# A change to a kernel

A Trainium2 kernel in raw Bass. Each change is traced through the code before it is run; then its result is given, and at the end why.

## The inputs

From the reference program:

~~~python
D_MODEL = 1024
BATCH = 1
SEQ = 512
DEPTH = 1
GRID_W = 64
CTX_LEN = 256
EPS = 1e-6
NA_HEADS = 8
HEAD_DIM = 64
NA_WIDTH = NA_HEADS * HEAD_DIM
NA_ROWS = 8
NA_COLS = 16
ROPE_THETA = 10000.0
SSD_HEADS = 8
SSD_HEAD_DIM = 64
SSD_WIDTH = SSD_HEADS * SSD_HEAD_DIM
SSD_GROUPS = 2
SSD_STATE = 128
SSD_CONV = 3
SSD_CHUNK = 128
GN = SSD_GROUPS * SSD_STATE
XBC_WIDTH = SSD_WIDTH + 2 * GN
MIX_WIDTH = NA_WIDTH + SSD_WIDTH
IN_WIDTH = 3 * NA_WIDTH + SSD_WIDTH + XBC_WIDTH + 2 * SSD_HEADS
D_FF = 2816
FFN_CONV = 3
N_MIXERS = 2
ATT_Q_HEADS = 16
ATT_KV_HEADS = 4
ATT_GROUP = ATT_Q_HEADS // ATT_KV_HEADS
ATT_HEAD_DIM = 64
WINDOW = 128
ATT_BLOCK = 128
REL_BUCKETS = 32
REL_MAX_DIST = 128
RET_HEADS = 4
RET_QK_DIM = D_MODEL // RET_HEADS
RET_V_DIM = 2 * RET_QK_DIM
RET_CHUNK = 128
ROPE_BASE = 10000.0
FFN_HIDDEN = -(-8 * D_MODEL // (3 * 256)) * 256
_drawn_inputs = setup_inputs
def setup_inputs(seed=0):
    out = dict(first_inputs(seed))
    for name, value in second_inputs(seed + 1).items():
        if name != "x":
            out[name + "_2"] = value
    return out
def setup_inputs(seed=0):
    import zlib
    import numpy as np
    out = dict(_drawn_inputs(seed))
    spreads = {}
    factors = {'ctx': 17.372,
     'rpb': 7.085,
     'ssd_conv_b': 8.0,
     'ssd_d': 8.0,
     'ffn_conv_b': 8.0,
     'att_sink_2': 8.0,
     'mix_norm_pre_2': 4.493,
     'mix_norm_post_2': 3.291,
     'ffn_norm_pre_2': 3.019,
     'ffn_norm_post_2': 4.415,
     'c_ctx': 5.075}
    for name, (base, spread) in spreads.items():
        noise = np.random.default_rng([zlib.crc32(name.encode()), seed]).standard_normal(out[name].shape)
        drawn = base * np.exp(spread * noise) if base else spread * noise
        out[name] = __import__('jax').numpy.asarray(drawn.astype(out[name].dtype))
    for name, factor in factors.items():
        out[name] = (out[name] * factor).astype(out[name].dtype)
    return out
~~~

## The kernel

This version passes the check below. Parts that the changes do not touch are left out, as marked.

~~~python
from contextlib import ExitStack
import concourse.bass as bass
import numpy as np
from concourse import mybir
ALU = mybir.AluOpType
ACT = mybir.ActivationFunctionType
F32 = mybir.dt.float32
F32R = mybir.dt.float32r
AX_X = mybir.AxisListType.X
P = 128
D = 1024
DC = D // P
S = 512
CTX = 256
ROWS = 8
# ... lines 16 to 24 left out
BLK = 2048
B_IN, B_OUT, B_UP, B_DOWN = 0, 12, 16, 38
# ... lines 27 to 33 left out
VARIANT = [0, 1, 1, 2]
VAR_AT = [16, 8, 0]
# ... lines 36 to 50 left out
A_KT, A_KCT, A_X, A_XST, A_BT, A_CT, A_COS, A_SIN, A_TMP = 10752, 12800, 13824, 17920, 19968, 20992, 22016, 22528, 23040
# ... lines 52 to 55 left out
A_XR, A_HID, A_ACC2, A_T, A_SQ = 0, 4096, 15360, 21504, 23552
# ... lines 57 to 59 left out
        self.eng, self.sem, self.n, self.turn = eng, sem, 0, 0
# ... lines 61 to 65 left out
        self.turn, self.per, self.at = i * per, per, self.n
# ... lines 67 to 69 left out
def build(nc, T):
    es = ExitStack()
    with es:
        def sb(name, shape, dt=F32):
            return es.enter_context(nc.sbuf_tensor(name, shape, dt))
        def sem(name):
            return es.enter_context(nc.semaphore(name))
        ps = [es.enter_context(nc.psum_tensor(f"bank{i}", [P, 512], F32)) for i in range(8)]
        w_raw = [sb(f"w_raw{s}", [P, BLK]) for s in range(2)]
        w_hi = [sb(f"w_hi{s}", [P, BLK], F32R) for s in range(2)]
        w_lo = [sb(f"w_lo{s}", [P, BLK], F32R) for s in range(2)]
        h_hi = sb("h_hi", [P, DC, S], F32R)
        h_lo = sb("h_lo", [P, DC, S], F32R)
# ... lines 83 to 87 left out
        small = sb("small", [P, 1024])
# ... lines 89 to 99 left out
        def A(at, *dims):
            return view(arena, at, *dims)
        def par_(name, rows=P):
            return par[0:rows, PCOL[name][0]:PCOL[name][0] + PCOL[name][1]]
        def con_(name):
            return con[:, CCOL[name][0]:CCOL[name][0] + CCOL[name][1]]
        ident, trif, trib, ones = con_("ident"), con_("trif"), con_("trib"), con_("ones")
# ... lines 107 to 109 left out
        modb = view(small, 64, 32)
        gain2 = view(small, 96, DC)
# ... lines 112 to 121 left out
        par_in, con_in, x_in, ctx_in, wdt_in, x_again, cs_in, con2_in = map(sem, (
            "par_in", "con_in", "x_in", "ctx_in", "wdt_in", "x_again", "cs_in", "con2_in"))
        raw_in = [sem(f"raw_in{s}") for s in range(2)]
        ada_in = [sem(f"ada_in{s}") for s in range(2)]
        row_in = [sem(f"row_in{s}") for s in range(4)]
        hi_done, lo_done = sem("hi_done"), sem("lo_done")
        half_used = sem("half_used")
        tile_free = sem("tile_free")
        z_done = sem("z_done")
        ctx_done, ctx_free = sem("ctx_done"), sem("ctx_free")
        silu_done, ada_used = sem("silu_done"), sem("ada_used")
        row_done, row_out, modt_done, mod_ready = sem("row_done"), sem("row_out"), sem("modt_done"), sem("mod_ready")
        dve_ch = sem("dve_chain")
        sq_done, sq_used, mean_done = sem("sq_done"), sem("sq_used"), sem("mean_done")
        xn_done, aff_done, h_low, hctx_ready = sem("xn_done"), sem("aff_done"), sem("h_low"), sem("hctx_ready")
        tap_done, tap_silu = sem("tap_done"), sem("tap_silu")
        dt_done, dt_act, dt_dve = sem("dt_done"), sem("dt_act"), sem("dt_dve")
        tr_done, tr_even, tr_odd = sem("tr_done"), sem("tr_even"), sem("tr_odd")
        col_done, modb_ready = sem("col_done"), sem("modb_ready")
        brow_done, brow_sb, brow_out, copies_out = sem("brow_done"), sem("brow_sb"), sem("brow_out"), sem("copies_out")
        bias_in, bias2_in = sem("bias_in"), sem("bias2_in")
        down_done, down_free = sem("down_done"), sem("down_free")
        low_chunks_read = sem("low_chunks_read")
        g_hi, g_split = sem("g_hi"), sem("g_split")
        out_ready, out_done = sem("out_ready"), sem("out_done")
        yn_done, xr_odd, out_odd = sem("yn_done"), sem("xr_odd"), sem("out_odd")
        at1 = {n: sem(f"att1_{n}") for n in ("zero", "scores", "top", "nmax", "probs", "rinv", "norm", "ptr", "pt", "pv", "ohi", "olo")}
        at2 = {n: sem(f"att2_{n}") for n in ("zero", "scores", "nmax", "probs", "sinkin", "sinke", "rinv", "norm",
                                              "ptr", "pt_act", "pt_dve", "pv", "ohi", "olo")}
        sd = {n: sem(f"ssd_{n}") for n in ("tr", "tok", "cs", "col", "wend", "xw", "st", "stf", "cb", "cbf", "bc",
# ... lines 152 to 156 left out
        X, XR, HC = A(A_X, DC, S), A(A_XR, DC, S), A(A_HCTX, DC, CTX)
# ... lines 158 to 169 left out
        def load_ada(eng, src, c, off=0):
# ... lines 171 to 173 left out
        def load_block(sp, b, off=0, wait_pe=False):
            if b >= 2 or not isinstance(off, int):
                sp.wait_ge(lo_done, (b - 1) + off)
                if wait_pe:
                    sp.wait_ge(half_used, 2 * (b - 1))
            src = T["w"][bass.ds(b + off, 1)].rearrange("a p n -> p (a n)")
            sp.dma_start(w_raw[b % 2][:], src).then_inc(raw_in[b % 2], 16)
        def high(act, b, off=0):
            act.wait_ge(raw_in[b % 2], 16 * (b // 2 + 1) + off * 8)
            if b >= 2:
                act.wait_ge(half_used, 2 * (b - 1) + 2 * off)
            nc.scalar.activation(w_hi[b % 2][:], w_raw[b % 2][:], ACT.Copy).then_inc(hi_done, 1)
        def low(pool, b, off=0):
            pool.wait_ge(hi_done, b + 1 + off)
            if b >= 2:
                pool.wait_ge(half_used, 2 * (b - 1) + 2 * off)
# ... lines 190 to 192 left out
            last.then_inc(lo_done, 1)
        def chunk_products(b, ft, bank, k):
            hi, lo = (w[b % 2][:, :].rearrange("p (f k n) -> p f k n", f=2, k=DC) for w in (w_hi, w_lo))
            for m, (w, x) in enumerate(((hi, h_hi), (hi, h_lo), (lo, h_hi))):
                last = nc.tensor.matmul(bank[:, :], w[:, ft, k, :], x[:, k, :], start=k == 0 and m == 0, stop=k == DC - 1 and m == 2)
            return last
        def products(pe, b, ft, bank, off=0):
            if ft == 0:
                pe.wait_ge(lo_done, b + 1 + off)
            for k in range(DC):
                last = chunk_products(b, ft, bank, k)
            last.then_inc(half_used, 1)
        def lead(pe, b, h_from, ctx_product=None):
            pe.wait_ge(lo_done, b + 1)
            for k in range(DC):
                if k == DC - 1 and ctx_product:
                    ctx_product(0)
                    ctx_product(1)
                pe.wait_ge(h_low, h_from + k + 1)
                for ft in (0, 1):
                    last = chunk_products(b, ft, ps[ft], k)
                    if k == DC - 1:
                        last.then_inc(half_used, 1)
            pe.wait_ge(lo_done, b + 2)
            for ft in (0, 1):
                if ctx_product:
                    ctx_product(2 + ft)
                for k in range(DC):
                    last = chunk_products(b + 1, ft, ps[2 + ft], k)
                last.then_inc(half_used, 1)
        def down_products(pe, b, off, gslot, first, last_block):
            pe.wait_ge(lo_done, b + 1 + off)
            hi, lo = (w[b % 2][:, :].rearrange("p (k f n) -> p k f n", k=2, f=DC) for w in (w_hi, w_lo))
            def product(k, f):
                for m, (w, x) in enumerate(((hi, h_hi), (hi, h_lo), (lo, h_hi))):
# ... lines 228 to 230 left out
            if last_block:
                for f in range(DC):
# ... lines 233 to 235 left out
                    else:
                        a.then_inc(half_used, 1)
                        b.then_inc(half_used, 1)
            else:
                for k in range(2):
                    for f in range(DC):
                        last = product(k, f)
                    last.then_inc(half_used, 1)
        root_done, sink_ready, scale_done, scale_out, sqf_done, sqf_used, fold = map(sem, (
            "root_done", "sink_ready", "scale_done", "scale_out", "sqf_done", "sqf_used", "fold"))
        rcol = {r: small[:, 1000:1004] for r in range(7)}
        rcol[1], fcol, f_root, both_scale = small[:, 1016:1018], small[:, 1004:1008], small[:, 1008:1012], small[:, 1012:1016]
        def squares(act, r, c, src, buf, n=S):
            k = 8 * r + c
            if k >= 2:
                act.wait_ge(sq_used, k - 1)
            nc.scalar.activation(buf[:, k % 2, 0:n], src, ACT.Square).then_inc(sq_done, 1)
        def add_squares(dve, r, c, buf, n=S):
            k = 8 * r + c
            dve.wait_ge(sq_done, k + 1)
# ... lines 256 to 262 stand in the diff
            else:
                nc.vector.tensor_tensor(s, s, buf[:, k % 2, 0:n], ALU.add).then_inc(sq_used, 1)
        def mean(pe, r, buf, bank, n=S):
            pe.wait_ge(sq_used, 8 * r + 8)
            s = buf[:, 2, 0:n] if r != 1 else tmp[:, 3, 0:n]
# ... lines 268 to 281 stand in the diff
            return last
        def affine(act, m, gain, shift, xn, hb):
            for c in range(DC):
                k = 8 * m + c
                act.wait_ge(xn_done, k + 1)
                src = xn[:, c % 2, :] if m else X[:, c, :]
                nc.scalar.activation(h_hi[:, c, :], src, ACT.Identity, bias=shift(c), scale=gain(c))
                if k >= 2:
                    act.wait_ge(h_low, k - 1)
                nc.scalar.activation(hb[:, c % 2, :], src, ACT.Identity, bias=shift(c),
                                     scale=gain(c)).then_inc(aff_done, 1)
        def normalise(dve, m, src, xn, hb, bank):
            for c in range(DC + 1):
                if c < DC:
                    k = 8 * m + c
                    if k >= 2:
                        dve.wait_ge(aff_done, k - 1)
                    nc.vector.tensor_tensor(xn[:, c % 2, :], src[:, c, :], ps[bank][:, :], ALU.mult).then_inc(xn_done, 1)
                if c >= 1:
# ... lines 301 to 309 stand in the diff
        F_OUT, F_UP, F_QKV, F_O, F_UP2 = 20, 28, 72, 84, 92
        def tokens(v, c0, w):
            return v.rearrange("p (r c) -> p r c", r=ROWS)[:, :, c0:c0 + w]
        TR = []
        vwin = A(A_VWIN, 2, 4, 128)
        for t in range(4):
            for half in range(2):
                TR.append(([vwin[:, half, f, :] for f in range(4)], vkey[:, 2 * t + half, :]))
        for c in range(2):
            TR.append(([vcT[:, f, c * 128:(c + 1) * 128] for f in range(4)], vctx[:, c, :]))
# ... lines 320 to 322 left out
        for c in range(0, 6, 2):
            src = [(bT, k * 128) if k < 4 else (bcT, (k - 4) * 128) for k in (c, c + 1)]
            TR.append(([v[:, f, at:at + 128] for v, at in src for f in range(2)],
# ... lines 326 to 328 left out
        prob1, pt1 = [A(at, 512) for at in A_PROB], [A(at, 4, 256) for at in A_PT]
# ... lines 330 to 367 left out
        def out1(G, odd):
            j, t = G // 4, G % 4
            rows, at = slice(64 * odd, 64 * odd + 64), 128 * odd
            hi, lo = (h[rows, j:j + 1, :].rearrange("p a (r t c) -> p (a t) r c", r=ROWS, t=4)[:, t] for h in (h_hi, h_lo))
            return hi, lo, ps[7][rows, at:at + 128].rearrange("p (r c) -> p r c", r=ROWS)
        def attention1_act(act):
# ... lines 374 to 388 left out
            def out_high(G):
                act.wait_ge(s["pv"], G + 1)
                for odd in range(2):
                    hi, lo, src = out1(G, odd)
                    nc.scalar.activation(hi, src, ACT.Copy).then_inc(s["ohi"], 1)
# ... lines 394 to 403 left out
        def attention1_dve(dve):
            s = at1
            def top(G, odd):
                j, t, u = G // 4, G % 4, 2 * G + odd
                local = ps[u % 3][:, 0:256].rearrange("p (r c) -> p r c", r=ROWS)
                at, col = VAR_AT[VARIANT[t]], slice(u % 16, u % 16 + 1)
                dve.wait_ge(s["scores"], u + 1)
                nc.vector.tensor_tensor(local, local, mask[:, VARIANT[t]], ALU.add).then_inc(s["top"], 1)
# ... lines 412 to 416 left out
            def inverse(G):
                two = slice(2 * G % 16, 2 * G % 16 + 2)
                dve.wait_ge(s["probs"], 2 * G + 2)
                nc.vector.reciprocal(row_inv[:, two], row_sum[:, two]).then_inc(s["rinv"], 1)
            def out_low(G):
                for odd in range(2):
                    dve.wait_ge(s["ohi"], 2 * G + odd + 1)
                    hi, lo, src = out1(G, odd)
                    nc.vector.tensor_tensor(lo, src, hi, ALU.subtract).then_inc(s["olo"], 1)
# ... lines 426 to 443 left out
        def span2(G):
            g, t = G // 4, G % 4
            lo, hi = max(t - 1, 0), min(t + 1, 3) + 1
# ... lines 447 to 449 left out
        def attention2_pe(pe):
            s = at2
            def scores(G, hq):
                g, t, lo, hi = span2(G)
# ... lines 454 to 458 left out
            def turn(G, hq):
                g, t, lo, hi = span2(G)
# ... lines 461 to 467 left out
            def weigh(G):
                g, t, lo, hi = span2(G)
# ... lines 470 to 493 left out
        def attention2_act(act):
            s = at2
            def exp(G, hq):
                g, t, lo, hi = span2(G)
# ... lines 498 to 504 left out
            def copy(G, hq):
                g, t, lo, hi = span2(G)
# ... lines 507 to 513 left out
            def out_high(G):
                g, t, lo, hi = span2(G)
# ... lines 516 to 537 left out
        def attention2_dve(dve, link):
# ... lines 539 to 541 left out
            def top(G, hq):
                g, t, lo, hi = span2(G)
# ... lines 544 to 559 left out
            def out_low(G):
                g, t, lo, hi = span2(G)
# ... lines 562 to 565 left out
            def copy(G):
                g, t, lo, hi = span2(G)
# ... lines 568 to 589 left out
        def attention2_pool(pool):
            s = at2
            for G in range(NG):
                g, t, lo, hi = span2(G)
# ... lines 594 to 641 left out
        def ssd_pe(pe):
# ... lines 643 to 668 left out
            def outputs(c):
# ... lines 670 to 673 left out
                for h in range(HEADS):
                    hp, hh = h // 2, h % 2
                    out = ps[5 + c % 2][64 * hh:64 * hh + 64, hp * 128:(hp + 1) * 128]
                    cols = slice(h * 64, h * 64 + 64)
# ... lines 678 to 868 left out
        def _(pool):
# ... lines 870 to 889 left out
            nc.gpsimd.memset(A(A2_K, 4096), 0.0).then_inc(at2["zero"], 1)
# ... lines 891 to 894 left out
            def odd_sums(base, done):
                for f in range(1, DC, 2):
                    pool.wait_ge(yn_done, base + f + 1)
                    nc.gpsimd.tensor_tensor(XR[:, f, :], XR[:, f, :], YN[:, f, :], ALU.add).then_inc(done, 1)
# ... lines 899 to 903 left out
        def _(pe):
# ... lines 905 to 913 left out
            spread(pe, 0, 4).then_inc(scale_out, 1)
# ... lines 915 to 920 left out
            spread(pe, 1, 5, CTX).then_inc(scale_out, 1)
# ... lines 922 to 930 left out
            def w_in_tile(n, off=0, ctx=True):
                pe.wait_ge(tile_free, n - 3 + off)
                if ctx:
                    if n % 2 == 0:
                        pe.wait_ge(lo_done, n // 2 + 1 + off // 2)
# ... lines 936 to 963 left out
            pe.wait_ge(tile_free, 20)
# ... lines 965 to 991 left out
            def tiles(b0, f0, turns):
                with pe.Fori(0, turns) as i:
                    for n in range(4):
                        pe.wait_ge(tile_free, f0 + n - 3 + 4 * i)
                        products(pe, b0 + n // 2, n % 2, ps[n], 2 * i)
            def last_turn(b, f):
                for n in (0, 1):
                    pe.wait_ge(tile_free, f + n - 3)
                    products(pe, b, n, ps[n])
                pe.wait_ge(tile_free, f)
                pe.wait_ge(lo_done, b + 2)
                for k in range(4):
                    for ft in (0, 1):
                        last = chunk_products(b + 1, ft, ps[2 + ft], k)
                last.then_inc(low_chunks_read, 1)
                for ft in (0, 1):
                    for k in range(4, DC):
                        last = chunk_products(b + 1, ft, ps[2 + ft], k)
                    last.then_inc(half_used, 1)
            def lead_half(k0, k1):
                for k in range(k0, k1):
                    for n in range(4):
                        chunk_products(B_OUT + n // 2, n % 2, ps[n], k)
            def rest(b0, f0, turns):
                tiles(b0 + 2, f0 + 4, turns - 1)
# ... lines 1017 to 1025 left out
                down_products(pe, b0 + 10, 0, 0, False, True)
            y_spread(pe)
            lead_half(0, 4)
            for k in range(4, DC):
                pe.wait_ge(sd["lo"], k - 3)
                for ft in (0, 1):
                    last = chunk_products(B_OUT, ft, ps[ft], k)
                    if k == DC - 1:
                        last.then_inc(half_used, 1)
            for ft in (0, 1):
# ... lines 1036 to 1046 stand in the diff
            down(B_DOWN, 0)
            pe.wait_ge(down_free, 1)
            pe.wait_ge(ada_used, 48)
            for f in range(48):
                last = nc.tensor.matmul(ps[0][:, f:f + 1], acc2[:, f * 128:(f + 1) * 128], ones[:, 0:1], start=True, stop=True)
            last.then_inc(col_done, 1)
            pe.wait_ge(down_free, 8)
            pe.wait_ge(sqf_used, 8)
            for t in range(4):
                nc.tensor.matmul(ps[4][:, 4 + t:5 + t], SQF[:, 2, t * P:(t + 1) * P], con_("mean")[:, 0:1], start=True, stop=True)
            mean(pe, 3, SQ2, 4)
            pe.wait_ge(fold, 4)
            spread(pe, 3, 5, of=both_scale).then_inc(scale_out, 1)
            spread(pe, 3, 6).then_inc(scale_out, 1)
            pe.wait_ge(mod2_ready, 1)
            lead(pe, B_QKV, 16)
            rest(B_QKV, F_QKV, 3)
            pe.wait_ge(tile_free, F_QKV + 4)
            for t in range(4):
                for f in range(2):
                    at = (t % 2) * 256 + f * 128
                    last = nc.tensor.transpose(ps[4 + t // 2][:, at:at + 128], vt2[:, f, t * 128:(t + 1) * 128], ident)
            last.then_inc(v2_done, 1)
            pe.wait_ge(v2_free, 4)
            pe.wait_ge(tile_free, F_O)
# ... lines 1072 to 1074 left out
            mean(pe, 4, SQ2, 4)
            spread(pe, 4, 4).then_inc(scale_out, 1)
            for f in range(DC):
                pe.wait_ge(sq_done, 40 + f + 1)
                for t in range(4):
                    last = nc.tensor.matmul(ps[5][:, t:t + 1], SQ2[:, f % 2, t * P:(t + 1) * P], con_("mean")[:, 0:1],
                                            start=f == 0 and t == 0, stop=f == DC - 1 and t == 3)
                    if t == 2 and f == DC - 1:
                        last.then_inc(sq_used, 1)
                last.then_inc(sq_used if f < DC - 1 else mean_done, 1)
            spread(pe, 5, 5).then_inc(scale_out, 1)
            pe.wait_ge(tile_free, F_UP2)
# ... lines 1087 to 1089 left out
            pe.wait_ge(tile_free, F_UP2 + 44)
            down(B_DOWN2, 11)
            mean(pe, 6, SQ2, 4)
            spread(pe, 6, 4).then_inc(scale_out, 1)
        @block.scalar
        def _(act):
# ... lines 1096 to 1122 left out
            for n, (kind, j) in enumerate(KINDS):
                if 5 <= n < 19:
                    load_ada(act, T["ada1"][n + 5], n + 5)
                if kind in ("xs", "b", "c"):
# ... lines 1127 to 1130 left out
                    for dst, src, buf, made, summed in todo:
                        act.wait_ge(made, n + 1)
# ... lines 1133 to 1138 left out
                        nc.scalar.activation(dst[:, j, :], buf, ACT.Silu).then_inc(tap_silu, 1)
                if kind == "z" and j == 0:
                    act.wait_ge(dt_done, 1)
                    act.wait_ge(tile_free, 20)
                    nc.scalar.activation(dtrow[0][:, 0:S], ps[6][0:16, :], ACT.Identity, bias=par_("dtb", 16))
                    nc.scalar.activation(dtrow[0][:, S:], ps[7][0:16, 0:CTX], ACT.Identity, bias=par_("dtb", 16)).then_inc(dt_act, 1)
# ... lines 1145 to 1149 left out
                if kind == "z":
                    act.wait_ge(half_used, n + 1)
# ... lines 1152 to 1164 left out
            def gate(b0, f0, conv_taps, u, i=0):
                act.wait_ge(tile_free, f0 + 2 * u - 2 + 4 * i)
                act.wait_ge(half_used, 2 * b0 + 2 * u + 1 + 4 * i)
                buf, bank = HB2[:, u % 2, :], ps[2 * (u % 2)]
                if conv_taps:
                    j = 2 * i + u
                    nc.scalar.activation(buf, bank[:, :], ACT.Identity, bias=fconv[:, 3, bass.ds(j, 1)],
                                         scale=fconv[:, 1, bass.ds(j, 1)]).then_inc(tap_done, 1)
                    act.wait_ge(tile_free, f0 + 2 * u + 1 + 4 * i)
                    nc.scalar.activation(buf, buf, ACT.Silu).then_inc(tap_silu, 1)
                else:
                    nc.scalar.activation(buf, bank[:, :], ACT.Silu).then_inc(tap_silu, 1)
                high(act, b0 + u + 2, 2 * i)
            def glu(b0, f0, conv_taps, n):
# ... lines 1179 to 1182 left out
                for t in range(2):
                    act.wait_ge(low_chunks_read, n)
                    nc.scalar.activation(h_hi[:, 2 * t:2 * t + 2, :], HID[:, 2 * t:2 * t + 2, :], ACT.Copy).then_inc(g_hi, 1)
                gate(b0, f0, conv_taps, 21)
            def hidden_high(b0, t, off=0):
                act.wait_ge(half_used, 2 * b0 + (2 * (t - 1) if t >= 2 else 0) + 2 * off)
                src = HID[:, bass.ds(2 * t + 2 * off, 2), :]
                nc.scalar.activation(h_hi[:, 2 * (t % 2):2 * (t % 2) + 2, :], src, ACT.Copy).then_inc(g_hi, 1)
            def down_act(b0, f_end):
                act.wait_ge(tile_free, f_end)
                high(act, b0 + 2)
                with act.Fori(0, 4) as i:
                    for t in (2, 3):
# ... lines 1196 to 1208 stand in the diff
            high(act, 50)
            for f in range(DC):
                act.wait_ge(down_free, f + 1)
                squares(act, 3, f, XR[:, f, :], SQ2)
                if f == 0:
                    act.wait_ge(ada_used, 48)
                if f >= 2:
                    act.wait_ge(sqf_used, f - 1)
                nc.scalar.activation(SQF[:, f % 2, :], XR[:, f, :], ACT.Square, scale=par_("final")[:, f:f + 1]).then_inc(sqf_done, 1)
            root(act, 3, 4)
            act.wait_ge(fold, 2)
            nc.scalar.activation(f_root, fcol, ACT.Sqrt, bias=con_("eps")).then_inc(fold, 1)
            act.wait_ge(mod2_ready, 1)
            affine(act, 2, lambda c: gain3[:, c:c + 1], lambda c: mod2[:, c:c + 1], XN2, HB2)
            for b in range(B_QKV, B_O):
                high(act, b + 2)
            attention2_act(act)
            for n in range(8):
                act.wait_ge(tile_free, F_O + n + 1)
                squares(act, 4, n, YN[:, n, :], SQ2)
                if n % 2:
                    high(act, B_O + n // 2 + 2)
            root(act, 4, 4)
            for f in range(DC):
# ... lines 1233 to 1236 left out
                squares(act, 5, f, XR[:, f, :], SQ2)
            root(act, 5, 5)
            affine(act, 3, lambda c: gain4[:, c:c + 1], lambda c: mod2[:, 24 + c:25 + c], XN2, HB2)
# ... lines 1240 to 1246 left out
        def _(dve):
            link = Chain(dve, dve_ch)
            def add_ada1(c):
# ... lines 1250 to 1256 left out
                else:
                    nc.vector.scalar_tensor_tensor(out=dst, in0=src, scalar=by, in1=dst, op0=ALU.mult, op1=ALU.add).then_inc(ada_used, 1)
# ... lines 1259 to 1273 left out
            def outer_taps(buf, src, w, m, n, done):
                link(nc.vector.scalar_tensor_tensor(out=buf[:, 1:n], in0=src[:, 0:n - 1], scalar=w[:, 0, m], in1=buf[:, 1:n],
                                                    op0=ALU.mult, op1=ALU.add))
                nc.vector.scalar_tensor_tensor(out=buf[:, 0:n - 1], in0=src[:, 1:n], scalar=w[:, 2, m], in1=buf[:, 0:n - 1],
                                               op0=ALU.mult, op1=ALU.add).then_inc(done, 1)
# ... lines 1279 to 1281 left out
            dve.wait_ge(scale_out, 1)
            for c in range(DC):
                nc.vector.tensor_tensor(X[:, c, :], X[:, c, :], ps[4][:, :], ALU.mult).then_inc(xn_done, 1)
# ... lines 1285 to 1293 left out
            dve.wait_ge(scale_out, 2)
            nc.vector.tensor_tensor(HC, HC, ps[5][:, 0:CTX].unsqueeze(1).to_broadcast([P, DC, CTX]), ALU.mult).then_inc(hctx_scaled, 1)
            dve.wait_ge(wdt_h, 1)
            nc.vector.tensor_tensor(wdt_lo[:], wdt[:], wdt_hi[:], ALU.subtract).then_inc(wdt_ready, 1)
            for c in range(DC):
                dve.wait_ge(aff_done, c + 1)
                nc.vector.tensor_tensor(h_lo[:, c, :], HB1[:, c % 2, :], h_hi[:, c, :], ALU.subtract).then_inc(h_low, 1)
            dve.wait_ge(con2_in, 16)
            dve.wait_ge(cs_in, 16)
            def rope(src, dst, scale):
# ... lines 1304 to 1309 left out
                if scale == 1.0:
                    nc.vector.tensor_tensor(dst, tmp[:, 0, :], tmp[:, 1, :], ALU.add).then_inc(tile_free, 1)
# ... lines 1312 to 1316 left out
                last.then_inc(tile_free, 1)
            taps = 0
            for n, (kind, j) in enumerate(KINDS):
                if kind == "z":
                    break
                bank, cbank = ps[n % 4], ps[4 + n % 2][:, 0:CTX]
                if n:
                    dve.wait_ge(tile_free, n)
# ... lines 1325 to 1330 left out
                dve.wait_ge(half_used, n + 1)
# ... lines 1332 to 1337 left out
                elif kind == "v":
                    nc.vector.tensor_copy(vT[:, j, :], bank[:, :]).then_inc(tile_free, 1)
# ... lines 1340 to 1348 left out
                if n == 3:
                    dve.wait_ge(brow_done, 1)
                    nc.vector.tensor_tensor(brow, ps[7][0:16, :], negrow, ALU.add).then_inc(brow_sb, 1)
# ... lines 1352 to 1358 left out
            nc.vector.tensor_scalar(r[2], r[1], 1.0, None, ALU.add).then_inc(dt_dve, 1)
            dve.wait_ge(dt_dve, 2)
            link(nc.vector.tensor_scalar(r[3], r[2], -1.0, None, ALU.add))
            nc.vector.tensor_tensor(r[1], r[1], r[3], ALU.subtract).then_inc(dt_dve, 1)
# ... lines 1363 to 1367 left out
            nc.vector.scalar_tensor_tensor(out=r[0], in0=r[0], scalar=0.0, in1=r[3], op0=ALU.max, op1=ALU.add).then_inc(dt_dve, 1)
# ... lines 1369 to 1382 left out
            for k in range(1, N_TR, 2):
                if k == TR_DT:
# ... lines 1385 to 1389 left out
                    for d in range(2):
                        last = nc.vector.tensor_tensor(tmp48[:, d, :].rearrange("p (c h) -> p c h", c=6), tot[:, d],
                                                       cscol[:, d, :].rearrange("p (c h) -> p c h", c=6), ALU.subtract)
# ... lines 1393 to 1395 left out
                for w in (k + 1, k + 2):
                    if w < 8:
                        window(w)
            dve.wait_ge(sd["wend"], 2)
            for d in range(2):
                w = wend[:, d, :].rearrange("p (c h) -> p c h", c=6)
                last = nc.vector.tensor_tensor(w, w, dtok[:, :, 8 * d:8 * d + 8], ALU.mult)
            last.then_inc(sd["wend"], 1)
            dve.wait_ge(sd["wend"], 3)
            dve.wait_ge(bias_in, 16 * 9)
# ... lines 1406 to 1419 stand in the diff
                nc.vector.tensor_tensor(h_lo[:, part, :], HID[:, bass.ds(2 * t + 2 * off, 2), :], h_hi[:, part, :],
                                        ALU.subtract).then_inc(g_split, 1)
            def gated(u, i=0):
                j, buf, bank = 2 * i + u, HB2[:, u % 2, :], 2 * (u % 2)
                dve.wait_ge(tap_done, 14 + u + 1 + 2 * i)
                outer_taps(buf, ps[bank], fconv, bass.ds(j, 1), S, tile_free)
                add_ada2(u, 2 * i)
                dve.wait_ge(tap_silu, 14 + u + 1 + 2 * i)
                dve.wait_ge(half_used, 2 * B_UP + 2 * u + 2 + 4 * i)
                nc.vector.tensor_tensor(HID[:, bass.ds(j, 1), :].rearrange("p a n -> p (a n)"), buf, ps[bank + 1][:, :],
                                        ALU.mult).then_inc(tile_free, 1)
# ... lines 1431 to 1448 left out
            for f in range(DC):
                dve.wait_ge(*((down_done, f + 1) if f < DC - 1 else (half_used, 2 * B_QKV)))
                nc.vector.scalar_tensor_tensor(out=XR[:, f, :], in0=ps[f][:, :], scalar=modb[:, 24 + f:25 + f], in1=XR[:, f, :],
                                               op0=ALU.mult, op1=ALU.add).then_inc(down_free, 1)
                if f:
                    add_squares(dve, 3, f - 1, SQ2)
            add_squares(dve, 3, 7, SQ2)
            dve.wait_ge(col_done, 2)
            link(nc.vector.tensor_tensor(mod2, ps[0][:, 0:48], par_("adab2"), ALU.add))
            link(nc.vector.scalar_tensor_tensor(out=gain3, in0=mod2[:, 8:16], scalar=1.0, in1=par_("mixpre"), op0=ALU.add, op1=ALU.mult))
            nc.vector.tensor_tensor(gain3, gain3, par_("final"), ALU.mult)
            nc.vector.scalar_tensor_tensor(out=gain4, in0=mod2[:, 32:40], scalar=1.0, in1=par_("ffnpre"), op0=ALU.add, op1=ALU.mult)
# ... lines 1461 to 1476 stand in the diff
            for n in range(12):
                dve.wait_ge(half_used, 2 * B_QKV + n + 1)
                bank = ps[n % 4]
                if n < 2:
                    dve.wait_ge(at2["zero"], 1)
                    for k in range(4):
                        to, of = slice(64 * (k % 2), 64 * (k % 2) + 64), slice(64 * (k // 2), 64 * (k // 2) + 64)
                        last = nc.vector.tensor_copy(k2[to, 2 * n + k // 2, k % 2, :], bank[of, :])
                elif n < 4:
                    last = nc.vector.tensor_copy(vt2[:, n - 2, :], bank[:, :])
                else:
                    last = nc.vector.tensor_scalar(q2[:, n - 4, :], bank[:, :], 0.125, None, ALU.mult)
                last.then_inc(tile_free, 1)
            dve.wait_ge(v2_done, 1)
            for t in range(4):
                src = ps[4 + t // 2][:, 256 * (t % 2):256 * (t % 2) + 256].rearrange("p (g n) -> p g n", g=4)
                nc.vector.tensor_copy(vtok2[:, t].rearrange("p g (b n) -> p g b n", b=2),
                                      src.unsqueeze(2).to_broadcast([P, 4, 2, 64])).then_inc(v2_free, 1)
            attention2_dve(dve, link)
            for n in range(8):
                dve.wait_ge(half_used, 2 * B_O + n + 1)
                nc.vector.tensor_copy(YN[:, n, :], ps[n % 4][:, :]).then_inc(tile_free, 1)
                add_squares(dve, 4, n, SQ2)
            def add_normed(r, bank, post, done):
                for f in range(DC):
                    nc.vector.scalar_tensor_tensor(out=YN[:, f, :], in0=YN[:, f, :], scalar=post[:, f:f + 1], in1=ps[bank][:, :],
                                                   op0=ALU.mult, op1=ALU.mult).then_inc(yn_done, 1)
                    if f % 2 == 0:
# ... lines 1505 to 1514 stand in the diff
                dve.wait_ge(half_used, 2 * B_UP2 + 2 * u + 2 + 4 * i)
                nc.vector.tensor_tensor(HID[:, bass.ds(2 * i + u, 1), :].rearrange("p a n -> p (a n)"), HB2[:, u % 2, :],
                                        ps[2 * (u % 2) + 1][:, :], ALU.mult).then_inc(tile_free, 2)
            with dve.Fori(0, 10) as i:
                gated2(0, i)
                gated2(1, i)
            gated2(20)
            hidden_low(11, 0)
            hidden_low(11, 1)
            gated2(21)
            down_dve(11, False)
            for f in range(DC):
                dve.wait_ge(*((down_done, 7 + f + 1) if f < DC - 1 else (half_used, 2 * B_END)))
                nc.vector.tensor_copy(YN[:, f, :], ps[f][:, :]).then_inc(down_free, 1)
                if f:
# ... lines 1530 to 1536 stand in the diff
    exact = nb // 2
    n = np.abs(rel)
    nf = np.maximum(n, 1).astype(np.float32)
    ratio = np.log(nf / np.float32(exact)) / np.float32(np.log(MAX_DIST / exact))
    large = np.minimum(exact + (ratio * np.float32(nb - exact)).astype(np.int32), nb - 1)
    return np.where(rel > 0, nb, 0) + np.where(n < exact, n, large)
def constants():
    i = np.arange(P)
    f32 = np.float32
    trif = (i[:, None] <= i[None, :]).astype(f32)
# ... lines 1547 to 1567 left out
def kernel(**inputs):
# ... lines 1569 to 1571 left out
    def cols(v):
# ... lines 1573 to 1608 left out
    for name, v in p.items():
        at, n = PCOL[name]
# ... lines 1611 to 1629 left out
~~~

## The check

Each version is built for the chip and then run in the instruction-level simulator with its race detector on. The run must end, and the outputs must be finite and agree with the reference within bounds. A version can fail by a data race, a semaphore race, a deadlock, NaN or inf, wrong values, a read of memory that it has not written, or a refusal by the build. The simulator fills memory that was never written with NaN and refuses most reads of bytes that still belong to an earlier tile.

## Change 1, to the kernel above

~~~diff
--- before.py
+++ after.py
@@ -256,7 +256,9 @@
             if k:
                 dve.wait_ge(sq_used, k)
             if c == 0 and r >= 2:
-                dve.wait_ge(mean_done, r)
+                dve.wait_ge(*((mean_done, TURN[r]) if r != 2 else (mean_done, 2)))
+            if c == 0 and r == 3:
+                dve.wait_ge(half_mean, 2)
             s = buf[:, 2, 0:n] if r != 1 else tmp[:, 3, 0:n]
             if c == 0:
                 nc.vector.tensor_copy(s, buf[:, k % 2, 0:n]).then_inc(sq_used, 1)
@@ -268,14 +270,15 @@
             for t in range(n // P):
                 last = nc.tensor.matmul(ps[bank][:, t:t + 1], s[:, t * P:(t + 1) * P], con_("mean")[:, 0:1], start=True, stop=True)
             last.then_inc(mean_done, 1)
+        TURN = [0, 1, None, 2, 3, 4, 5]
         def root(act, r, bank, n=S):
-            act.wait_ge(mean_done, r + 1)
+            act.wait_ge(mean_done, TURN[r] + 1)
             nc.scalar.activation(rcol[r], ps[bank][:, 0:n // P], ACT.Sqrt, bias=con_("eps")).then_inc(root_done, 1)
         def scale_of(dve, r):
-            dve.wait_ge(root_done, r + 1)
+            dve.wait_ge(root_done, TURN[r] + 1)
             nc.vector.reciprocal(rcol[r], rcol[r]).then_inc(scale_done, 1)
         def spread(pe, r, bank, n=S, of=None):
-            pe.wait_ge(scale_done, r + 1)
+            pe.wait_ge(scale_done, TURN[r] + 1)
             col = rcol[r] if of is None else of
             for t in range(n // P):
                 last = nc.tensor.matmul(ps[bank][:, t * P:(t + 1) * P], col[:, t:t + 1].to_broadcast([P, P]), ident, start=True, stop=True)
@@ -301,9 +304,59 @@
                     dve.wait_ge(aff_done, 8 * m + c)
                     nc.vector.tensor_tensor(h_lo[:, c - 1, :], hb[:, (c - 1) % 2, :], h_hi[:, c - 1, :],
                                             ALU.subtract).then_inc(h_low, 1)
+        HALF = [slice(0, 256), slice(256, 512)]
+        half_done, half_out, half_sq, half_used_sq, half_mean, half_root, half_scale, half_spread = map(sem, (
+            "half_done", "half_out", "half_sq", "half_used_sq", "half_mean", "half_root", "half_scale", "half_spread"))
+        xn_a, aff_a, low_a = sem("xn_a"), sem("aff_a"), sem("low_a")
+        half_col = small[:, 1020:1024]
+        def half_chunk(b, ft, bank, k, half):
+            hi, lo = (w[b % 2][:, :].rearrange("p (f k n) -> p f k n", f=2, k=DC) for w in (w_hi, w_lo))
+            for m, (w, x) in enumerate(((hi, h_hi), (hi, h_lo), (lo, h_hi))):
+                last = nc.tensor.matmul(ps[bank][:, HALF[half]], w[:, ft, k, :], x[:, k, HALF[half]],
+                                        start=k == 0 and m == 0, stop=k == DC - 1 and m == 2)
+            return last
+        def mean_half(pe, h, half, buf, bank):
+            for t in (2 * half, 2 * half + 1):
+                last = nc.tensor.matmul(ps[bank][:, t:t + 1], buf[:, 2, t * P:(t + 1) * P], con_("mean")[:, 0:1], start=True, stop=True)
+            last.then_inc(half_mean, 1)
+        def root_half(act, h, half, bank):
+            act.wait_ge(half_mean, 2 * h + half + 1)
+            cols = slice(2 * half, 2 * half + 2)
+            nc.scalar.activation(half_col[:, cols], ps[bank][:, cols], ACT.Sqrt, bias=con_("eps")).then_inc(half_root, 1)
+        def scale_half(dve, h, half):
+            dve.wait_ge(half_root, 2 * h + half + 1)
+            cols = slice(2 * half, 2 * half + 2)
+            nc.vector.reciprocal(half_col[:, cols], half_col[:, cols]).then_inc(half_scale, 1)
+        def spread_half(pe, h, half, bank):
+            pe.wait_ge(half_scale, 2 * h + half + 1)
+            for t in (2 * half, 2 * half + 1):
+                last = nc.tensor.matmul(ps[bank][:, t * P:(t + 1) * P], half_col[:, t:t + 1].to_broadcast([P, P]), ident,
+                                        start=True, stop=True)
+            last.then_inc(half_spread, 1)
+        def product_half(dve, m, h, half, c, src, xn, bank, gain):
+            made, low, at = (xn_done, h_low, 8 * m) if half else (xn_a, low_a, 8 * h)
+            if c == 0:
+                dve.wait_ge(half_spread, 2 * h + half + 1)
+            if c >= 4:
+                dve.wait_ge(low, at + c - 3)
+            nc.vector.scalar_tensor_tensor(out=xn[:, c % 4, HALF[half]], in0=src[:, c, HALF[half]], scalar=gain(c),
+                                           in1=ps[bank][:, HALF[half]], op0=ALU.mult, op1=ALU.mult).then_inc(made, 1)
+        def high_half(act, m, h, half, c, xn, shift):
+            made, done, at = (xn_done, aff_done, 8 * m) if half else (xn_a, aff_a, 8 * h)
+            act.wait_ge(made, at + c + 1)
+            nc.scalar.activation(h_hi[:, c, HALF[half]], xn[:, c % 4, HALF[half]], ACT.Identity, bias=shift(c)).then_inc(done, 1)
+        def low_half(dve, m, h, half, c, xn, shift):
+            done, low, at = (aff_done, h_low, 8 * m) if half else (aff_a, low_a, 8 * h)
+            dve.wait_ge(done, at + c + 1)
+            nc.vector.scalar_tensor_tensor(out=h_lo[:, c, HALF[half]], in0=xn[:, c % 4, HALF[half]], scalar=shift(c),
+                                           in1=h_hi[:, c, HALF[half]], op0=ALU.add, op1=ALU.subtract).then_inc(low, 1)
+        def gain_of2(c):
+            return gain2[:, c:c + 1]
+        def shift2(c):
+            return modb[:, 8 + c:9 + c]
         SQ1, SQ2, SQF = A(A_TMP, 3, 512), A(A_SQ, 3, 512), view(ada, 0, 3, 512)
         HB1 = A(A_BT, 2, 512)
-        XN2, HB2 = A(A_T, 2, 512), A(A_T + 1024, 2, 512)
+        XN2, HB2 = A(A_T, 4, 512), A(A_T + 1024, 2, 512)
         wdt_hi, wdt_lo = sb("w_dt_hi", [P, DC * 16], F32R), sb("w_dt_lo", [P, DC * 16], F32R)
         wdt_ready, hctx_scaled, xr_done, v2_done, v2_free, mod2_ready, wdt_h, vwin_ready = map(sem, (
             "wdt_ready", "hctx_scaled", "xr_done", "v2_done", "v2_free", "mod2_ready", "wdt_h", "vwin_ready"))
@@ -1036,11 +1089,47 @@
                 for k in range(4, DC):
                     last = chunk_products(B_OUT + 1, ft, ps[2 + ft], k)
                 last.then_inc(half_used, 1)
-            rest(B_OUT, F_OUT, 2)
-            mean(pe, 2, SQ2, 4)
-            spread(pe, 2, 4).then_inc(scale_out, 1)
+            for n in (4, 5):
+                pe.wait_ge(tile_free, F_OUT + n - 3)
+                products(pe, B_OUT + 2, n - 4, ps[n - 4])
+            pe.wait_ge(tile_free, F_OUT + 4)
+            pe.wait_ge(lo_done, B_OUT + 4)
+            def last_tile(ft, bank, half, k0=0, k1=DC):
+                for k in range(k0, k1):
+                    last = half_chunk(B_OUT + 3, ft, bank, k, half)
+                return last
+            last_tile(0, 2, 0).then_inc(half_done, 1)
+            last_tile(1, 3, 0).then_inc(half_done, 1)
+            last_tile(0, 4, 1).then_inc(half_used, 1)
+            pe.wait_ge(half_used_sq, 2)
+            mean_half(pe, 0, 0, SQ2, 6)
+            last_tile(1, 5, 1, 0, 4)
+            spread_half(pe, 0, 0, 7)
+            last_tile(1, 5, 1, 4).then_inc(half_used, 1)
+            pe.wait_ge(tile_free, F_OUT + 6)
+            pe.wait_ge(lo_done, B_UP + 1)
+            for k in range(DC):
+                pe.wait_ge(low_a, k + 1)
+                for ft in (0, 1):
+                    half_chunk(B_UP, ft, ft, k, 0)
+                if k == 2:
+                    pe.wait_ge(sq_used, 24)
+                    pe.wait_ge(half_root, 1)
+                    mean_half(pe, 0, 1, SQ2, 6)
+                if k == 6:
+                    spread_half(pe, 0, 1, 6)
+            for k in range(DC):
+                pe.wait_ge(h_low, 8 + k + 1)
+                for ft in (0, 1):
+                    last = half_chunk(B_UP, ft, ft, k, 1)
+                    if k == DC - 1:
+                        last.then_inc(half_used, 1)
             pe.wait_ge(tile_free, F_UP)
-            lead(pe, B_UP, 8)
+            pe.wait_ge(lo_done, B_UP + 2)
+            for ft in (0, 1):
+                for k in range(DC):
+                    last = chunk_products(B_UP + 1, ft, ps[2 + ft], k)
+                last.then_inc(half_used, 1)
             tiles(B_UP + 2, F_UP + 4, 9)
             last_turn(B_UP + 20, F_UP + 40)
             pe.wait_ge(tile_free, F_QKV)
@@ -1196,13 +1285,30 @@
                         hidden_high(b0, t, 2 * i)
                         high(act, b0 + t + 1, 2 * i)
                 hidden_high(b0, 10)
-            for n in range(8):
+            for n in range(6):
                 act.wait_ge(tile_free, F_OUT + n + 1)
                 squares(act, 2, n, XR[:, n, :], SQ2)
                 if n % 2:
                     high(act, B_OUT + n // 2 + 2)
-            root(act, 2, 4)
-            affine(act, 1, lambda c: gain2[:, c:c + 1], lambda c: modb[:, 8 + c:9 + c], XN2, HB2)
+            for n in (6, 7):
+                act.wait_ge(half_out, n - 5)
+                act.wait_ge(sq_used, 16 + n - 1)
+                nc.scalar.activation(SQ2[:, n % 2, HALF[0]], XR[:, n, HALF[0]], ACT.Square).then_inc(half_sq, 1)
+            def second_square(n):
+                act.wait_ge(tile_free, F_OUT + n + 1)
+                nc.scalar.activation(SQ2[:, n % 2, HALF[1]], XR[:, n, HALF[1]], ACT.Square).then_inc(sq_done, 1)
+            second_square(6)
+            root_half(act, 0, 0, 6)
+            for c in range(DC):
+                high_half(act, 1, 0, 0, c, XN2, shift2)
+                if c == 0:
+                    second_square(7)
+                if c == 3:
+                    high(act, B_UP + 1)
+                if c == 4:
+                    root_half(act, 0, 1, 6)
+            for c in range(DC):
+                high_half(act, 1, 0, 1, c, XN2, shift2)
             glu(B_UP, F_UP, True, 1)
             down_act(B_DOWN, F_QKV)
             high(act, 49)
@@ -1406,14 +1512,51 @@
             attention1_dve(dve)
             ssd_dve(dve, link)
             dve.wait_ge(x_again, 16)
-            for n in range(8):
+            for n in range(6):
                 dve.wait_ge(half_used, 2 * B_OUT + n + 1)
                 nc.vector.scalar_tensor_tensor(out=XR[:, n, :], in0=ps[n % 4][:, :], scalar=modb[:, n:n + 1], in1=XR[:, n, :],
                                                op0=ALU.mult, op1=ALU.add).then_inc(tile_free, 1)
                 add_squares(dve, 2, n, SQ2)
-            scale_of(dve, 2)
-            dve.wait_ge(scale_out, 3)
-            normalise(dve, 1, XR, XN2, HB2, 4)
+            def half_residual(n, half):
+                bank = ps[n - 4 if half == 0 else n - 2]
+                nc.vector.scalar_tensor_tensor(out=XR[:, n, HALF[half]], in0=bank[:, HALF[half]], scalar=modb[:, n:n + 1],
+                                               in1=XR[:, n, HALF[half]], op0=ALU.mult, op1=ALU.add)\
+                    .then_inc(tile_free if half else half_out, 1)
+            def half_sum(n, half, done):
+                nc.vector.tensor_tensor(SQ2[:, 2, HALF[half]], SQ2[:, 2, HALF[half]], SQ2[:, n % 2, HALF[half]], ALU.add)\
+                    .then_inc(done, 1)
+            dve.wait_ge(sq_used, 22)
+            for n in (6, 7):
+                dve.wait_ge(half_done, n - 5)
+                half_residual(n, 0)
+                dve.wait_ge(half_sq, n - 5)
+                if n == 7:
+                    dve.wait_ge(half_used_sq, 1)
+                half_sum(n, 0, half_used_sq)
+            dve.wait_ge(half_used, 2 * B_OUT + 7)
+            half_residual(6, 1)
+            dve.wait_ge(sq_done, 23)
+            half_sum(6, 1, sq_used)
+            scale_half(dve, 0, 0)
+            for c in range(DC + 1):
+                if c < DC:
+                    product_half(dve, 1, 0, 0, c, XR, XN2, 7, gain_of2)
+                if c:
+                    low_half(dve, 1, 0, 0, c - 1, XN2, shift2)
+                if c == 0:
+                    dve.wait_ge(half_used, 2 * B_OUT + 8)
+                    half_residual(7, 1)
+                if c == 1:
+                    dve.wait_ge(sq_done, 24)
+                    dve.wait_ge(sq_used, 23)
+                    half_sum(7, 1, sq_used)
+                if c == 5:
+                    scale_half(dve, 0, 1)
+            for c in range(DC + 1):
+                if c < DC:
+                    product_half(dve, 1, 0, 1, c, XR, XN2, 6, gain_of2)
+                if c:
+                    low_half(dve, 1, 0, 1, c - 1, XN2, shift2)
             def hidden_low(g0, t, off=0):
                 dve.wait_ge(g_hi, g0 + t + 1 + off)
                 part = slice(2 * (t % 2), 2 * (t % 2) + 2)
@@ -1461,16 +1604,16 @@
             nc.vector.tensor_tensor(post1, mod2[:, 16:24], par_("mixpost"), ALU.mult)
             nc.vector.tensor_tensor(post2, mod2[:, 40:48], par_("ffnpost"), ALU.mult).then_inc(mod2_ready, 1)
             scale_of(dve, 3)
-            dve.wait_ge(scale_done, 4)
+            dve.wait_ge(scale_done, 3)
             nc.vector.tensor_tensor(fcol, rcol[3], rcol[3], ALU.mult).then_inc(fold, 1)
             dve.wait_ge(fold, 1)
             nc.vector.tensor_tensor(fcol, fcol, ps[4][:, 4:8], ALU.mult).then_inc(fold, 1)
             dve.wait_ge(fold, 3)
             link(nc.vector.reciprocal(both_scale, f_root))
             nc.vector.tensor_tensor(both_scale, both_scale, rcol[3], ALU.mult).then_inc(fold, 1)
+            dve.wait_ge(scale_out, 3)
+            normalise(dve, 2, XR, XN2, HB2, 5)
             dve.wait_ge(scale_out, 4)
-            normalise(dve, 2, XR, XN2, HB2, 5)
-            dve.wait_ge(scale_out, 5)
             for f in range(DC):
                 nc.vector.scalar_tensor_tensor(out=XR[:, f, :], in0=XR[:, f, :], scalar=par_("final")[:, f:f + 1], in1=ps[6][:, :],
                                                op0=ALU.mult, op1=ALU.mult).then_inc(xr_done, 1)
@@ -1505,10 +1648,10 @@
                         dve.wait_ge(yn_done, 8 * (r // 5) + f + 1)
                         nc.vector.tensor_tensor(XR[:, f, :], XR[:, f, :], YN[:, f, :], ALU.add).then_inc(done, 1)
             scale_of(dve, 4)
-            dve.wait_ge(scale_out, 6)
+            dve.wait_ge(scale_out, 5)
             add_normed(4, 4, post1, xr_done)
             scale_of(dve, 5)
-            dve.wait_ge(scale_out, 7)
+            dve.wait_ge(scale_out, 6)
             normalise(dve, 3, XR, XN2, HB2, 5)
             def gated2(u, i=0):
                 dve.wait_ge(tap_silu, 36 + u + 1 + 2 * i)
@@ -1530,7 +1673,7 @@
                     add_squares(dve, 6, f - 1, SQ2)
             add_squares(dve, 6, 7, SQ2)
             scale_of(dve, 6)
-            dve.wait_ge(scale_out, 8)
+            dve.wait_ge(scale_out, 7)
             add_normed(6, 4, post2, out_ready)
 def t5_bucket(rel):
     nb = BUCKETS // 2
~~~

### Trace

1. Hunks in order.
- `add_squares`: first-chunk wait goes through `TURN`; r=3 also waits `half_mean` 2.
- `root`, `scale_of`, `spread`: wait counts become `TURN[r] + 1`.
- Helpers: eleven semaphores, `half_col` = small[1020:1024], half-width (256-column) products, means, roots, spreads and hi/lo splits. `XN2` grows to 4 slots, over `HB2`.
- PE: block 15 runs by halves into ps2, ps3 (half 0) and ps4, ps5 (half 1). Half 0 of norm 2 overlaps it, and the B_UP products into ps0, ps1 follow it; ps6, ps7 hold mean and scale.
- ACT: chunks 6 and 7 are squared by halves; `high_half` replaces `affine` 1; block 17 is rounded at c=3.
- DVE: half residuals, sums, products, lows.
- Tail: `scale_done` and `scale_out` constants drop by one.

2. Do the renumbered counts agree? Norm 2 no longer raises `mean_done`, `root_done`, `scale_done` or `scale_out`. Means now finish in order r0, r1, r3, r4, r5, r6, so r3 reaches 3 and r6 reaches 6, which is TURN+1. The first copy of r=4 waits `mean_done` 3 (r3 read), and r=6 waits 5. `scale_out` becomes 3 and 4 for the r3 pair, then 5, 6, 7; the DVE waits are 3, 4, 5, 6, 7. `scale_done` 3 is r3's. All agree.

3. Squares counters. `squares` n=0..5 raise `sq_done` to 22, `second_square` makes 23 and 24. `sq_used` goes to 22, then `half_sum(6,1)` 23 and `half_sum(7,1)` 24. Slot 0 for n=6 half 0 waits `sq_used` 21 (n=4 read); slot 1 waits 22. Norm 3 starts at k=24 with `sq_used` 23, as before. Are the running sums ordered on DVE, where the Trainium skill says a same-engine read after write is not safe by itself? `sq_used` 22, `half_used_sq` 1 and `sq_used` 23 are each waited before the dependent add. Closed.

4. PSUM banks. `tile_free` 24 (F_OUT+4) releases ps2 and ps3 before `last_tile(0, 2, 0)`. DVE reads ps2 at `half_done` 1 and ps3 at 2, while PE has moved on. `half_residual(6,1)` takes ps4 after `half_used` 31, (7,1) takes ps5 after 32. Could PE and ACT meet in ps6? `mean_half(0,0)` writes columns 0 and 1; ACT reads them; `mean_half(0,1)` is behind `pe.wait_ge(half_root, 1)`. The spread into ps6 columns 256-511 waits `half_scale` 2, which follows ACT's second root. DVE reads half 0 scale in ps7, half 1 in ps6, after `half_spread` 1 and 2. Earlier users of banks 4-7 sit in omitted lines; PE has passed `sd["lo"]` 4 by then, but their drains are not all printed.

5. Does a start flag destroy a partial sum? The skill's PSUM page says the first matmul clears the bits of a whole bank over the quadrants written, not the data. ps0 half 0 completes k=0..7 before half 1 starts; data in half 0 stays. ps5's k=0..3 and k=4..7 parts are separated only by a spread into ps7. ps2 and ps4 hold different halves. No open group is cleared.

6. h_hi and h_lo overwritten under PE? `high_half` c=0 half 0 writes columns 0-255 while block 15's half 1 still reads columns 256-511: disjoint. Half 0 reads ended at `half_done` 2, which DVE waited before `half_spread` 1. Half 1 writes follow `half_spread` 2, issued in B_UP's k=6, after all block 15 matmuls; DVE also waited `half_used` 32.

7. XN2 overlap. A_T 21504 + 2048 = 23552 = A_SQ, so SQ2 is untouched. HB2 equals slots 2 and 3. Could `gate` write HB2 too soon? It waits `half_used` 2*16+1 = 33, and PE reaches that only after `h_low` 16, the last read of XN2. `normalise` 2 and 3 use slots 0 and 1 with HB2, as before. Slot reuse: product c=4 waits `low_a` 1, which is low of c=0, itself after ACT's `aff_a` 1. c=7 waits 4, low of c=3. Half 1 uses other columns and `h_low` 8+c-3. Good.

8. Same-engine reads on DVE. XR chunk 6 half 0 is written by residual, squared by ACT after `half_out`, and DVE waits `half_sq`; half 1 goes through `tile_free` and `sq_done` 23, 24. `low_half` reads XN2 after `aff`, which followed `made`. gain2 is now read by DVE instead of ACT; its writer is omitted. Whether DVE knows that write complete depends on where the writer stands, which the printed lines do not show.

9. Deadlock by hand. DVE: residual and sum of 6 and 7 half 0, then 6 half 1, then `scale_half(0,0)` needing `half_root` 1. ACT: squares 6, 7, `second_square(6)` needing `tile_free` 27, then root. PE: 31, mean, half of the ps5 product, spread needing `half_scale` 1, rest giving 32. Progress. DVE c=0 then does product 0 and residual (7,1) to 28; ACT finishes high 0, then `second_square(7)`; DVE c=1 runs low 0 and sum to 24. PE k=2 needs `low_a` 3 (DVE c=3) and 24; ACT root at c=4 needs that mean; its highs 0-4 come before, so DVE c=3 is reachable. DVE c=5 scales; PE k=6 needs `low_a` 7 (DVE c=7), then spreads. Half 1 follows. No cycle.

10. Weights. Removing n=7 drops `high` of block 17; it returns as `high(act, B_UP + 1)` at c=3, with `half_used` 32 available. Block 16 is rounded at n=5 behind `half_used` 30, which PE's products of block 14 give before any wait on it. PE waits `lo_done` 17 and 18. Then `half_used` reaches 33, 34 and 35, 36, and `tile_free` 28 = F_UP matches.

11. Values and legality. `product_half` has one PSUM input; `low_half` has SBUF inputs only. hi = round(xn + shift), lo = xn + shift - hi, with gain already multiplied in: the same split. `half_col` ends at column 1024, clear of `rcol[1]` at 1016-1017.

12. Forecast: the riskiest access is ACT's half 0 write of h_hi during block 15's half 1, closed by `HALF` and `half_done` 2. Remaining doubt lies in omitted writers of gain2 and older drains of banks 6 and 7. A pass is the likeliest outcome.

Verdict before the run: it passes the check (chance of passing: 83 in 100).

### Result

The version passed the check. It also gave the right result on a Trainium2 chip.

## Why change 1 passed

A near version deadlocked:

~~~text
DeadlockException: Deadlock detected!
simulate(): machine quiescent with 64 timeline(s) still parked — deadlock:
  core 0 I-2513: parked on SemWait { wait: SyncWait { sync_type: semaphore, id: 231, ant_name: Some("low_a"), wait_mode: sem_ge_imm, wait_value: Some(5), wait_reg: None }, receive_overhead_ns: 29 }
  core 0 I-2532: parked on DeviceAcqu
~~~

From that version to this one:

~~~diff
--- before.py
+++ after.py
@@ -1306,5 +1306,5 @@
                 if c == 3:
                     high(act, B_UP + 1)
-                if c == 5:
+                if c == 4:
                     root_half(act, 0, 1, 6)
             for c in range(DC):
@@ -1551,5 +1551,5 @@
                     dve.wait_ge(sq_used, 23)
                     half_sum(7, 1, sq_used)
-                if c == 4:
+                if c == 5:
                     scale_half(dve, 0, 1)
             for c in range(DC + 1):
~~~

The break could come most easily in half 0 of norm 2, where ACT and DVE each park the second half's root and scale inside a loop that feeds the other. ACT runs `high_half` before `root_half` in a trip, and `high_half` c waits `xn_a` c+1. DVE runs product c, low c-1, then `scale_half(dve, 0, 1)`, which waits `half_root` 2.

Here the root stands at `if c == 4:`, so ACT needs only `xn_a` 5, product 4. The scale stands at `if c == 5:`, after products 0 to 5 and low 4; low 4 needs `aff_a` 5, which ACT raises before the root. The root's mean, at PE k=2, needs `low_a` 3 and `sq_used` 24, from DVE c=3 and c=1. No cycle.

In the near version the root stood at c=5, behind `high_half` 5 and thus product 5 (`xn_a` 6). The scale stood at c=4, ahead of product 5. Each waited for the other. Low 3 had left `low_a` at 4, so the PE loop, likely at k=4, parks on `low_a` 5 as printed. The other parked lines are cut off.

By the code, either edit alone would break this cycle (not run): with both at c=4, product 4 is issued before the scale's wait, and with both at c=5, product 5 is. The deciding rule comes from the code: in-order queues with these waits; the message agrees.

The trace in hindsight. Step 9 decided it, and the forecast was right. Step 9's counts hold: PE k=2 needs `low_a` 3, given at DVE c=3, and k=6 needs `low_a` 7, given at c=7. It is thin where the near version fails: it says "DVE c=5 scales" without setting the scale against ACT's `xn_a` wait in the root's trip (5 at c=4, met by product 4).

Steps 4 and 8 rested on left-out lines: older drains of banks 6 and 7, and the writer of `gain2`. The simulator's pass shows no race there in its run; the chip separately gave the right result.

To carry over. When a normalisation is split into halves interleaved on two in-order queues, list for each inserted root or scale which loop trip of the other engine it needs, and check that this trip's producer is issued before the wait that depends on it.
